# A change to a kernel

A Trainium2 kernel in raw Bass for eight cores. Each change is traced through the code before it is run; then its result is given, and at the end why.

## The inputs

From the reference program:

~~~python
D_MODEL = 1024
BATCH = 8
SEQ = 4096
DEPTH = 2
D_MIX = D_MODEL
D_A = D_MIX // 2
D_B = D_MIX - D_A
CHUNK = 128
H_A = 4
HD_A = D_A // H_A
H_B = 4
HD_B = D_B // H_B
CONV_W = 31
D_FF = 4 * D_MODEL
IN_COLS = 2 * D_A + 2 * D_B
EPS = 1e-6
def setup_inputs(seed: int = 0) -> dict:
    key = jax.random.key(seed)
    ks = jax.random.split(key, 20)
    f32 = jnp.float32
    nrm = lambda k, shape, scale: jax.random.normal(k, shape, f32) * scale
    return {
        "x": jax.random.normal(ks[0], (BATCH, SEQ, D_MODEL), f32),
        "norm1_g": 1.0 + nrm(ks[1], (DEPTH, D_MODEL), 0.05),
        "w_in": nrm(ks[2], (DEPTH, D_MODEL, IN_COLS), D_MODEL ** -0.5),
        "sgu_ln_g": 1.0 + nrm(ks[3], (DEPTH, D_A), 0.05),
        "sgu_ln_b": nrm(ks[4], (DEPTH, D_A), 0.02),
        "sgu_w": nrm(ks[5], (DEPTH, H_A, CHUNK, CHUNK), CHUNK ** -0.5),
        "sgu_b": 1.0 + nrm(ks[6], (DEPTH, H_A, CHUNK), 0.1),
        "conv_w": nrm(ks[7], (DEPTH, CONV_W, D_B), CONV_W ** -0.5),
        "conv_b": nrm(ks[8], (DEPTH, D_B), 0.02),
        "conv_ln_g": 1.0 + nrm(ks[9], (DEPTH, D_B), 0.05),
        "conv_ln_b": nrm(ks[10], (DEPTH, D_B), 0.02),
        "w_out": nrm(ks[11], (DEPTH, D_MIX, D_MODEL), D_MIX ** -0.5),
        "norm2_g": 1.0 + nrm(ks[12], (DEPTH, D_MODEL), 0.05),
        "w_ff1": nrm(ks[13], (DEPTH, D_MODEL, D_FF), D_MODEL ** -0.5),
        "w_ff2": nrm(ks[14], (DEPTH, D_FF, D_MODEL), D_FF ** -0.5),
        "final_g": 1.0 + nrm(ks[15], (D_MODEL,), 0.05),
    }
~~~

## The kernel

This version passes the check below. Parts that the changes do not touch are left out, as marked.

~~~python
import numpy as np
from contextlib import ExitStack
import concourse.bass as bass
import concourse.mybir as mybir
from concourse.bass_utils import run_bass_kernel_spmd
F32 = mybir.dt.float32
BF16 = mybir.dt.bfloat16
AF = mybir.ActivationFunctionType
ALU = mybir.AluOpType
AX = mybir.AxisListType
D = 1024
T = 4096
TB = 1024
# ... lines 14 to 17 left out
KW = 31
PH = 4
NM = TB // PH
NQ = (KW - 1 + PH - 1) // PH + 1
HALO = NQ - 1
NS = NQ * PH
O_G1, O_G2, O_GF, O_SLG, O_SLB, O_CB, O_CG, O_CBE = 0, 16, 32, 40, 48, 56, 88, 120
NPV = 152
T_WS, T_BIAS, T_TAP = 0, 1024, 2048
NPT = 2048 + 32 * NS
LI = 2
SLOTS = 8
FILLS = [("wi", 2), ("wi", 3), ("wi", 1), ("wi", 0)] + [("tap", g) for g in range(4)] + [("wo", 0), ("wo", 1)]
for _q in range(4):
    FILLS += [("w1", _q, 0), ("w1", _q, 1), ("w2", _q, 0), ("w2", _q, 1)]
NFILL = len(FILLS)
FILL_NO = {f: k for k, f in enumerate(FILLS)}
def slot_of(i, *fill):
    return (i * NFILL + FILL_NO[fill]) % SLOTS
def done_with(i, fill):
    kind = fill[0]
# ... lines 39 to 60 left out
class Counts:
# ... lines 62 to 64 left out
    def sem(self, kind):
        if kind not in self.handle:
            self.handle[kind] = self.stack.enter_context(self.nc.semaphore("s_" + kind))
        return self.handle[kind]
    def tick(self, kind, *key, by=1):
        self.value[kind] = self.value.get(kind, 0) + by
        self.now[(kind,) + key] = self.value[kind]
        return self.sem(kind), by
    def dma(self, kind, *key):
        return self.tick(kind, *key, by=16)
class Waits:
    def __init__(self, engine, counts):
        self.engine, self.counts, self.seen = engine, counts, {}
    def wait_ge(self, kind, *key):
        v = self.counts.known.get((kind,) + key)
        if v is None:
            assert not self.counts.known, (kind,) + key
            return
        if self.seen.get(kind, 0) < v:
            self.engine.wait_ge(self.counts.sem(kind), v)
            self.seen[kind] = v
def build_once(known):
    nc = bass.Bass("TRN2", target_bir_lowering=False)
    xT = nc.dram_tensor("xT", [D, T], F32, kind="ExternalInput").ap()
    w_in = nc.dram_tensor("w_in", [2 * D, 2048], F32, kind="ExternalInput").ap()
    w_out = nc.dram_tensor("w_out", [2 * D, D], F32, kind="ExternalInput").ap()
    w_ff1 = nc.dram_tensor("w_ff1", [2 * D, DFF], F32, kind="ExternalInput").ap()
    w_ff2 = nc.dram_tensor("w_ff2", [2 * DFF, D], F32, kind="ExternalInput").ap()
    pv_d = nc.dram_tensor("pv", [128, NPV], F32, kind="ExternalInput").ap()
# ... lines 94 to 101 stand in the diff
        return st.enter_context(nc.sbuf_tensor(name, shape, dt))
    X = sb("X", [128, 8, TB], F32)
    H = sb("H", [128, 8, TB], BF16)
    MIX = sb("MIX", [128, 8, TB], BF16)
    U = sb("U", [128, 4, TB], BF16)
    VN = sb("VN", [128, 8, 512], BF16)
    Fb = sb("F", [128, 2, 8, 512], BF16)
    GP = sb("GP", [128, 4, PH, HALO + NM], BF16)
    TAIL = sb("TAIL", [128, 2, 4, PH, HALO], BF16)
    SIG = sb("SIG", [128, 2, 512], F32)
    RT = sb("RT", [128, 2, 512], F32)
    SQ = sb("SQ", [128, 2, 1024], BF16)
    CS = sb("CS", [128, 2, NM], BF16)
    NSD = sb("NSD", [128, 2, 512], F32)
    W = sb("W", [128, SLOTS, 8, 512], BF16)
    TP8 = sb("TP8", [128, 32, 128], BF16)
    NSF = sb("NSF", [128, 512], F32)
    PV = sb("PV", [128, NPV], F32)
    TAPS = sb("TAPS", [128, 32, NS], BF16)
    MASK = sb("MASK", [128, 32], BF16)
# ... lines 122 to 127 stand in the diff
    CBC = sb("CBC", [128, 32], F32)
    ST = sb("ST", [128, 8, 6], F32)
    MV = sb("MV", [128, 8, 2], F32)
    SDV = sb("SDV", [128, 8], F32)
    RV = sb("RV", [128, 8], F32)
    EPSC = sb("EPSC", [128, 1], F32)
    PSA = st.enter_context(nc.psum_tensor("ps", [128, 4096], F32))
    def bank(b, n=1):
        return PSA[:, b * 512:(b + n) * 512]
    F_f32 = Fb[:].rearrange("p a b c -> p (a b c)").bitcast(F32)
    MIX_f32 = MIX[:].rearrange("p a b -> p (a b)").bitcast(F32)
    X2 = U[:].rearrange("p a b -> p (a b)").rearrange("p (t c) -> p t c", c=512)
    SIGf = SIG[:].rearrange("p a b -> p (a b)")
    NSDf = NSD[:].rearrange("p a b -> p (a b)")
    PT = F_f32[:, 0:NPT]
    NJF = F_f32[:, NPT:NPT + 128]
    def gv(tc):
        return F_f32[:, tc * 512:(tc + 1) * 512]
    def cc_buf(gi):
# ... lines 147 to 154 stand in the diff
        return PV[:, off + i: off + i + 1]
    def xs(dc, tt):
        return X[:, dc, tsl(tt)]
    def ms(dc, tt):
        return MIX_f32[:, dc * 512:(dc + 1) * 512]
    def sqbuf(name, dc):
        return X2[:, dc, :] if name == "u" else VN[:, dc, :]
    def tapflat(slot):
        return W[:, slot, :, :].rearrange("p a b -> p (a b)")
    def mean_ap(gi):
        return RT[:, gi // 2, (gi % 2) * NM:(gi % 2 + 1) * NM]
    relu_slots = [SIG[:, 0, :], SIG[:, 1, :], RT[:, 0, :], RT[:, 1, :]]
    NL = LI * NB
    def place(i):
        return i // LI, i % LI
    def is_last(i):
        return i % LI == LI - 1
# ... lines 172 to 181 left out
    def tensor_program():
        pe, on = nc.tensor, Waits(nc.tensor, C)
# ... lines 184 to 191 left out
        def claim(b, *by):
            if b in emptied:
                on.wait_ge(*emptied[b])
            emptied[b] = by
        def weights_in(i, *fill):
            if i == 0 and fill[0] == "wi" and fill[1] >= 2:
                return
            if fill[0] == "tap":
                if i >= LI:
                    on.wait_ge("tapld%d" % fill[1], i)
                return
            on.wait_ge("w%d" % slot_of(i, *fill), i, fill)
        def norm_sum(i, n, tt, buf):
            b = 6 + tt
            claim(b, "ln", i, n, tt)
            for dc in range(8):
                on.wait_ge("sq", i, n, tt, dc)
                mm = pe.matmul(bank(b), lhsT=ONESB[:], rhs=sqbuf(buf, dc), start=(dc == 0), stop=(dc == 7))
            mm.then_inc(*C.tick("ss", i, n, tt))
        def gated(i, tt, gi):
# ... lines 212 to 216 left out
            if i == 0:
                on.wait_ge("wq%d" % gi, i, 2)
            for dc in range(8):
                on.wait_ge("h", i, "n1", tt, dc)
                pe.matmul(bank(bv), lhsT=W[:, sv, dc, gi * 128:(gi + 1) * 128], rhs=H[:, dc, tsl(tt)],
                          start=(dc == 0), stop=(dc == 7))
            bg = next_bank()
            claim(bg, "tanh", i, tt, gi)
            if i == 0:
                on.wait_ge("wq%d" % gi, i, 3)
            for dc in range(8):
                mm = pe.matmul(bank(bg), lhsT=W[:, sg, dc, gi * 128:(gi + 1) * 128], rhs=H[:, dc, tsl(tt)],
                               start=(dc == 0), stop=(dc == 7))
            mm.then_inc(*C.tick("proj", i, tt, gi))
            proj_banks[(i, tt, gi)] = (bv, bg)
        def v_mm(i, tc):
            s = slot_of(i, "wi", 1)
            weights_in(i, "wi", 1)
            b = next_bank()
            claim(b, "gv", i, tc)
# ... lines 237 to 243 stand in the diff
            s = slot_of(i, "wi", 0)
            weights_in(i, "wi", 0)
            b = next_bank()
            claim(b, "ug", i, cc, tt)
            u_bank[(i, cc, tt)] = b
            for dc in range(8):
                mm = pe.matmul(bank(b), lhsT=W[:, s, dc, cc * 128:(cc + 1) * 128], rhs=H[:, dc, tsl(tt)],
                               start=(dc == 0), stop=(dc == 7))
            mm.then_inc(*C.tick("u", i, cc, tt))
        def conv_mm(i, gi):
            l = i % LI
            tapf = tapflat(slot_of(i, "tap", gi))
            weights_in(i, "tap", gi)
            on.wait_ge("spread%d" % gi, i)
            on.wait_ge("halo", i)
            b0 = 4 + 2 * (gi % 2)
            for a in range(PH):
# ... lines 261 to 267 left out
                for q in range(NQ):
                    lhs = tapf[:, (a * 8 + q) * 128:(a * 8 + q + 1) * 128] if q < 8 else TP8[:, (l * 4 + gi) * 4 + a, :]
                    mm = pe.matmul(o, lhsT=lhs, rhs=GP[:, gi, a, HALO - q:HALO - q + NM],
                                   start=(q == 0), stop=(q == NQ - 1))
            mm.then_inc(*C.tick("conv", i, gi))
# ... lines 273 to 279 left out
        def conv_var(i, pair):
            b = next_bank()
            claim(b, "cln", i, pair)
            var_bank[(i, pair)] = b
            for k in range(2):
                on.wait_ge("csq", i, 2 * pair + k)
                for a in range(PH):
                    mm = pe.matmul(bank(b)[:, k * NM:(k + 1) * NM], lhsT=ONESJ[:],
                                   rhs=SQ[:, k, a * NM:(a + 1) * NM], start=(a == 0), stop=(a == PH - 1))
            mm.then_inc(*C.tick("var", i, pair))
        def sgu_mm(i, h, cg):
# ... lines 291 to 294 left out
            for k in range(4):
                tc = cg * 4 + k
                on.wait_ge("vn", i, tc)
                mm = pe.matmul(bank(b)[:, k * 128:(k + 1) * 128], lhsT=VN[:, tc, h * 128:(h + 1) * 128],
                               rhs=WM[:, l * 4 + h, :], start=True, stop=True)
            mm.then_inc(*C.tick("sgu", i, h, cg))
        def wout_mm(i, tt, dco, b, kcs):
            s = slot_of(i, "wo", dco // 4)
            weights_in(i, "wo", dco // 4)
            for kc in kcs:
                if kc < 4:
                    on.wait_ge("sgu2", i, kc, tt)
                else:
                    on.wait_ge("gather%d" % (kc - 4), i)
                mm = pe.matmul(bank(b), lhsT=W[:, s, kc, (dco % 4) * 128:(dco % 4 + 1) * 128], rhs=mixv(kc, tt),
                               start=(kc == 0), stop=(kc == 7))
            if kcs[-1] == 7:
                mm.then_inc(*C.tick("wout", i, tt, dco))
# ... lines 313 to 317 left out
        def ff1_mm(i, q, tt, hc):
            s = slot_of(i, "w1", q, hc // 4)
            weights_in(i, "w1", q, hc // 4)
            b = next_bank()
            claim(b, "f", i, q, tt, hc)
            ff1_bank[(i, q, tt, hc)] = b
            for dc in range(8):
                on.wait_ge("h", i, "n2", tt, dc)
                mm = pe.matmul(bank(b), lhsT=W[:, s, dc, (hc % 4) * 128:(hc % 4 + 1) * 128], rhs=H[:, dc, tsl(tt)],
                               start=(dc == 0), stop=(dc == 7))
            mm.then_inc(*C.tick("ff1", i, q, tt, hc))
        def ff2_mm(i, q, tt, dco):
            s = slot_of(i, "w2", q, dco // 4)
            weights_in(i, "w2", q, dco // 4)
            b = next_bank()
            claim(b, "xf", i, q, tt, dco)
            ff2_bank[(i, q, tt, dco)] = b
            for hc in range(8):
                on.wait_ge("f", i, q, tt, hc)
# ... lines 337 to 342 stand in the diff
            more, last = has_more(i), is_last(i)
            set_banks([0, 1, 2, 3, 4, 5])
            carry = expand(carry_of(i))
            fol = following(4, len(carry))
            for gi in range(4):
                gated(i, 0, gi)
                for k in fol[gi]:
                    if carry[k][0] == "ss1":
                        norm_sum(i, "n1", 1, "u")
                    if carry[k][0] == "fs":
                        norm_sum(i - 1, "nf", 1, "v")
            for gi in range(4):
# ... lines 355 to 360 stand in the diff
                for hf in range(2):
                    claim(4 - hf, "add")
                    pe.matmul(bank(4 - hf), lhsT=ONESB[:], rhs=WM[:, hf * 4:hf * 4 + 4, :].rearrange("p a t -> p (a t)"),
                              start=True, stop=True).then_inc(*C.tick("wsum", hf))
            set_banks([0, 1, 2, 3])
            if i < LI:
                on.wait_ge("jones")
# ... lines 368 to 376 left out
            conv_var(i, 0)
            conv_mean(i, 2)
            conv_mm(i, 3)
            set_banks([0, 1, 2, 3, 4, 5])
            v_mm(i, 4)
            v_mm(i, 5)
            conv_mean(i, 3)
# ... lines 384 to 391 stand in the diff
            for h in range(4):
                sgu_mm(i, h, 0)
            for cc in range(4):
                u_mm(i, cc, 1)
# ... lines 396 to 399 left out
            for dco in range(6):
                b = next_bank()
                claim(b, "xo", i, 0, dco)
# ... lines 403 to 448 left out
    def scalar_program():
        act, on = nc.scalar, Waits(nc.scalar, C)
        def square(i, n, tt, dc, src, buf):
# ... lines 452 to 459 left out
            if dc == 0:
# ... lines 461 to 465 left out
                else:
                    if n == "n2":
                        on.wait_ge("sgu2", i, 3, 1)
                    elif i > 0:
                        on.wait_ge("ss", *((i - 1, "n2", 1) if tt == 0 else (i, "n1", 0)))
                    elif tt == 1:
                        on.wait_ge("ss", i, "n1", 0)
            act.activation(out=sqbuf(buf, dc), in_=src(dc, tt), func=AF.Square).then_inc(*C.tick("sq", i, n, tt, dc))
        def rstd(i, n, tt, ns, free=None):
# ... lines 475 to 478 left out
            act.activation(out=ns, in_=bank(6 + tt), func=AF.Ln, bias=EPSC[:], scale=1.0 / D).then_inc(*C.tick("ln", i, n, tt))
            on.wait_ge("ln", i, n, tt)
            act.activation(out=ns, in_=ns, func=AF.Exp, scale=-0.5).then_inc(*C.tick("rstd", i, n, tt))
        def rstd1(i, tt):
            rstd(i, "n1", tt, NSD[:, tt, :], ("h", i - 1, "n2", tt, 7) if i else None)
        def rstdf(i, tt):
            free = ("fin", i, 0, 7) if tt else (("fin", i - LI, 1, 7) if i >= LI else None)
            rstd(i, "nf", tt, NSF[:], free)
        def tanh(i, tt, gi):
            on.wait_ge("proj", i, tt, gi)
            if tt == 0 and gi < 2 and i > 0:
                on.wait_ge("f", i - 1, 3, 1, 7)
            elif tt or gi >= 2:
                on.wait_ge("glu", i, *((tt, gi - 2) if gi >= 2 else (0, gi + 2)))
            act.activation(out=SIG[:, gi % 2, :], in_=bank(proj_banks.get((i, tt, gi), (0, 0))[1]), func=AF.Tanh,
                           scale=0.5).then_inc(*C.tick("tanh", i, tt, gi))
        def v_gelu(i, tc):
            on.wait_ge("v", i, tc)
            if i == 0:
                on.wait_ge("add")
                on.wait_ge("wm")
                on.wait_ge("tapcast")
            elif tc == 0:
                on.wait_ge("ff2", i - 1, 3, 1, 7)
            act.activation(out=gv(tc), in_=bank(v_bank.get((i, tc), 0)), func=AF.Gelu).then_inc(*C.tick("gv", i, tc))
        def u_gelu(i, cc, tt):
            on.wait_ge("u", i, cc, tt)
            if cc == 0:
                on.wait_ge("ss", i, "n1", 1)
            act.activation(out=U[:, cc, tsl(tt)], in_=bank(u_bank.get((i, cc, tt), 0)),
                           func=AF.Gelu).then_inc(*C.tick("ug", i, cc, tt))
        def conv_mean(i, gi):
# ... lines 511 to 513 left out
            act.activation(out=mean_ap(gi), in_=bank(m_bank.get((i, gi), 0))[:, 0:NM],
                           func=AF.Identity).then_inc(*C.tick("cmean", i, gi))
        def conv_sq(i, gi):
# ... lines 517 to 519 left out
            elif i > 0:
                on.wait_ge("sgu2", i - 1, 3, 1)
            act.activation(out=SQ[:, gi % 2, :], in_=cc_buf(gi), func=AF.Square).then_inc(*C.tick("csq", i, gi))
        def ln_pair(i, p):
# ... lines 524 to 526 left out
            act.activation(out=RT[:, p, :], in_=bank(var_bank.get((i, p), 0)), func=AF.Ln, bias=EPSC[:],
                           scale=1.0 / 128.0).then_inc(*C.tick("cln", i, p))
            ts = slice(4 * p, 4 * p + 4)
            on.wait_ge("vstat", i, 4 * p + 3)
            act.activation(out=SDV[:, ts], in_=MV[:, ts, 1], func=AF.Ln, bias=EPSC[:],
                           scale=1.0).then_inc(*C.tick("vln", i, p))
            on.wait_ge("cln", i, p)
            act.activation(out=RT[:, p, :], in_=RT[:, p, :], func=AF.Exp, scale=-0.5).then_inc(*C.tick("crstd", i, p))
# ... lines 535 to 537 left out
            act.activation(out=RV[:, ts], in_=SDV[:, ts], func=AF.Exp, scale=-0.5).then_inc(*C.tick("vrstd", i, p))
        def silu(i, gi):
# ... lines 540 to 542 left out
            cc = cc_buf(gi)
# ... lines 544 to 563 left out
        for dc in range(8):
            square(0, "n1", 0, dc, xs, "u")
        rstd1(0, 0)
        for i in range(NL):
            more, last = has_more(i), is_last(i)
# ... lines 569 to 580 left out
            for gi in range(4):
                tanh(i, 1, gi)
# ... lines 583 to 593 left out
            silu(i, 0)
            silu(i, 1)
            conv_mean(i, 3)
            v_gelu(i, 4)
            v_gelu(i, 5)
# ... lines 599 to 609 stand in the diff
                square(i, "n2", 0, dco, xs, "v")
            square(i, "n2", 1, 0, xs, "u")
            n2_rstd(i, 0)
            for dco in range(1, 8):
                square(i, "n2", 1, dco, xs, "u")
            for q in range(3):
# ... lines 616 to 621 left out
                if more and q == 2:
                    for dc in range(8):
                        square(i + 1, "n1", 0, dc, ms, "u")
                    rstd(i + 1, "n1", 0, NSD[:, 0, :], ("h", i, "n2", 0, 7))
# ... lines 626 to 646 left out
            for dco in range(8):
                if last:
                    square(i, "nf", 1, dco, xs, "v")
                else:
                    square(i + 1, "n1", 1, dco, xs, "u")
        rstdf(NL - 1, 1)
    def vector_program():
        dve, on = nc.vector, Waits(nc.vector, C)
        def norm_h(i, n, tt, dc, src):
            l = i % LI
            on.wait_ge("pv", 0)
            on.wait_ge("rstd", i, n, tt)
            if n == "n2":
                on.wait_ge("u", i, 3, tt)
            elif i > 0:
                on.wait_ge("ff1", i - 1, 3, tt, 7)
# ... lines 663 to 671 stand in the diff
            on.wait_ge("rstd", i, "nf", tt)
            on.wait_ge("sq", i, "nf", tt, dc)
            on.wait_ge("xf", i, 3, tt, dc)
            dve.scalar_tensor_tensor(out=xs(dc, tt), in0=xs(dc, tt), scalar=pvc(O_GF, dc), in1=NSF[:], op0=ALU.mult,
                                     op1=ALU.mult).then_inc(*C.tick("fin", i, tt, dc))
        def final_step(i, tt, k):
            if k % 5 < 4:
                final_x(i, tt, (k // 5) * 4 + k % 5)
        def gate(i, tt, gi):
            on.wait_ge("tanh", i, tt, gi)
            if i and not is_last(i):
# ... lines 683 to 690 stand in the diff
            if a < 0:
# ... lines 692 to 712 stand in the diff
                              axis=AX.X).then_inc(*C.tick("cbs"))
        def late_consts():
            on.wait_ge("cbm")
            dve.tensor_tensor(out=CBC[:].rearrange("p (g a) -> p g a", a=PH),
                              in0=PV[:, O_CB:O_CB + 32].rearrange("p (g a) -> p g a", a=PH),
                              in1=bank(5)[:, 0:8].unsqueeze(2).to_broadcast([128, 8, PH]),
                              op=ALU.add).then_inc(*C.tick("cbc"))
            on.wait_ge("wsum", 1)
            for lh in range(8):
                o = dve.scalar_tensor_tensor(out=ADD[:, lh, :], in0=bank(4 - lh // 4)[:, (lh % 4) * 128:(lh % 4 + 1) * 128],
                                             scalar=pvc(O_SLB, lh), in1=PT[:, T_BIAS + lh * 128:T_BIAS + (lh + 1) * 128],
                                             op0=ALU.mult, op1=ALU.add)
            o.then_inc(*C.tick("add"))
        def conv_red(i, gi):
            l, b0 = i % LI, 4 + 2 * (gi % 2)
# ... lines 728 to 732 left out
            dve.tensor_reduce(out=CS[:, gi % 2, :], in_=bank(b0, 2).rearrange("p (a m) -> p m a", a=PH), op=ALU.add,
                              axis=AX.X).then_inc(*C.tick("csum", i, gi))
            dve.tensor_copy(out=TAIL[:, l, gi], in_=GP[:, gi, :, NM:NM + HALO]).then_inc(*C.tick("tail", i, gi))
        def conv_evac(i, gi):
# ... lines 737 to 740 left out
            elif gi == 0:
                on.wait_ge("wout", i - 1, 1, 7)
                if not is_last(i):
                    on.wait_ge("h", i, "n1", 1, 7)
            if gi == 2:
                on.wait_ge("glu", i, 1, 3)
            if gi == 3:
                on.wait_ge("h", i, "n1", 1, 7)
            cc = cc_buf(gi)
# ... lines 750 to 755 left out
        def conv_norm(i, gi):
# ... lines 757 to 760 left out
            dve.tensor_tensor(out=c3, in0=c3, in1=rs, op=ALU.mult).then_inc(*C.tick("cnorm", i, gi))
# ... lines 762 to 768 left out
        def v_norm(i, tc):
# ... lines 770 to 774 left out
            dve.tensor_scalar(out=VN[:, tc, :], in0=gv(tc), scalar1=MV[:, tc, 0:1], scalar2=RV[:, tc:tc + 1],
                              op0=ALU.subtract, op1=ALU.mult).then_inc(*C.tick("vn", i, tc))
        def sgu(i, h, cg):
            l = i % LI
            k = (cg * 4 + h) % 2
            on.wait_ge("sgu", i, h, cg)
            on.wait_ge("add")
            on.wait_ge("var", i, 1)
            if cg * 4 + h >= 2:
                p = cg * 4 + h - 2
                on.wait_ge("sgu2", i, p % 4, p // 4)
            tmp = SQ[:, k, 0:512]
            dve.scalar_tensor_tensor(out=tmp.rearrange("p (i t) -> p i t", i=4),
                                     in0=bank(sgu_bank.get((i, h, cg), 0)).rearrange("p (i t) -> p i t", i=4),
                                     scalar=pvc(O_SLG, l * 4 + h),
                                     in1=ADD[:, l * 4 + h, :].unsqueeze(1).to_broadcast([128, 4, 128]),
                                     op0=ALU.mult, op1=ALU.add).then_inc(*C.tick("sgu1", i, h, cg))
# ... lines 792 to 799 stand in the diff
                on.wait_ge("x%d" % dco, i, tt)
            else:
                on.wait_ge("sq", i, "n1", tt, dco)
            dve.tensor_tensor(out=xs(dco, tt), in0=bank(wout_bank.get((i, tt, dco), 0)), in1=xs(dco, tt),
                              op=ALU.add).then_inc(*C.tick("xo", i, tt, dco))
        def ff1_mul(i, q, tt, hc):
            on.wait_ge("relu", i, q, tt, hc)
            if q:
                on.wait_ge("ff2", i, q - 1, tt, 7)
            else:
                on.wait_ge("vn", i, 7)
            dve.tensor_tensor(out=Fb[:, tt, hc, :], in0=bank(ff1_bank.get((i, q, tt, hc), 0)),
                              in1=relu_slots[(q * 16 + tt * 8 + hc) % 4], op=ALU.mult).then_inc(*C.tick("f", i, q, tt, hc))
        def ff2_add(i, q, tt, dco):
# ... lines 814 to 816 left out
                on.wait_ge("h", i, "n2", tt, dco)
            else:
                on.wait_ge("xf", i, q - 1, tt, dco)
            dve.tensor_tensor(out=xs(dco, tt), in0=bank(ff2_bank.get((i, q, tt, dco), 0)), in1=xs(dco, tt),
# ... lines 821 to 837 stand in the diff
            nb, l = place(i)
            more, last = has_more(i), is_last(i)
            on.wait_ge("tailzero")
            for gi in range(4):
# ... lines 842 to 844 left out
                if i >= LI:
                    on.wait_ge("tail", i - LI, gi)
            dve.tensor_copy(out=GP[:, :, :, 0:HALO], in_=TAIL[:, l]).then_inc(*C.tick("halo", i))
            carry = expand(carry_of(i))
            fol = following(4, len(carry))
            for gi in range(4):
                gate(i, 0, gi)
                for k in fol[gi]:
                    what, dc = carry[k]
                    if what == "h1":
                        norm_h(i, "n1", 1, dc, xs)
# ... lines 856 to 927 left out
            for hc in range(8):
                ff1_mul(i, 3, 1, hc)
                for j in fol[hc]:
# ... lines 931 to 933 left out
                    elif what == "h0":
                        norm_h(i + 1, "n1", 0, k, xs)
            for dco in range(8):
                ff2_add(i, 3, 1, dco)
                if more:
                    norm_h(i + 1, "n1", 1, dco, ms)
        for k in range(10):
            final_step(NL - 1, 1, k)
    def pool_program():
        gp, on = nc.gpsimd, Waits(nc.gpsimd, C)
        src_of = {
            "wi": lambda l, f: w_in[l * D:(l + 1) * D, f[1] * 512:(f[1] + 1) * 512],
            "wo": lambda l, f: w_out[l * D:(l + 1) * D, f[1] * 512:(f[1] + 1) * 512],
            "w1": lambda l, f: w_ff1[l * D:(l + 1) * D, f[1] * 1024 + f[2] * 512:f[1] * 1024 + f[2] * 512 + 512],
# ... lines 948 to 964 stand in the diff
                if fill[0] == "tap":
                    continue
                s = slot_of(i, *fill)
                src = src_of[fill[0]](l, fill).rearrange("(kc p) c -> p kc c", p=128)
                if i == 0 and fill[0] == "wi" and fill[1] >= 2:
                    if fill[1] == 2:
                        continue
                    for q in range(4):
                        for c2 in (3, 2):
                            src = src_of["wi"](0, ("wi", c2)).rearrange("(kc p) c -> p kc c", p=128)
                            gp.dma_start(out=W[:, slot_of(0, "wi", c2), :, q * 128:(q + 1) * 128],
                                         in_=src[:, :, q * 128:(q + 1) * 128]).then_inc(*C.dma("wq%d" % q, 0, c2))
                            if c2 == 3:
                                C.now[("wq%d" % q, 0, 3)] = 32
                    continue
# ... lines 980 to 985 stand in the diff
    def sync_program():
        sp, on = nc.sync, Waits(nc.sync, C)
        def x_load(i, tt, dc):
            nb = i // LI
            if i > 0:
                on.wait_ge("out%d%d" % (tt, dc // 4), i - 1)
            t0 = nb * TB + tt * 512
            sp.dma_start(out=xs(dc, tt), in_=xT[dc * 128:(dc + 1) * 128, t0:t0 + 512]).then_inc(*C.dma("x%d" % dc, i, tt))
        def x_ahead(i, tt, dc):
            nb = i // LI
            t0 = nb * TB + tt * 512
            if tt == 0:
                on.wait_ge("wout", i - 1, 1, 7)
            else:
                on.wait_ge("h", i, "n1", 0, dc)
# ... lines 1001 to 1026 stand in the diff
            on.wait_ge("fin", i, tt, hf * 4 + 3)
            dst = outT.rearrange("(dc p) t -> p dc t", p=128)[:, hf * 4:hf * 4 + 4, c0:c0 + 512]
            sp.dma_start(out=dst, in_=X[:, hf * 4:hf * 4 + 4, tsl(tt)]).then_inc(*C.dma("out%d%d" % (tt, hf), i))
        for dc in range(8):
            x_load(0, 0, dc)
        sp.dma_start(out=PV[:], in_=pv_d).then_inc(*C.dma("pv", 0))
        for dc in range(8):
            x_load(0, 1, dc)
        sp.dma_start(out=PT, in_=pt_d).then_inc(*C.dma("pt", 0))
        for i in range(NL):
            more = has_more(i)
            if i >= LI:
                for gi in range(4):
                    on.wait_ge(*slot_before(i, "tap", gi))
                    on.wait_ge("tapst%d" % gi, i % LI)
                    s = slot_of(i, "tap", gi)
                    sp.dma_start(out=tapflat(s), in_=tapd[(i % LI) * 4 + gi]).then_inc(*C.dma("tapld%d" % gi, i))
            if i >= LI and i % LI == 0:
# ... lines 1045 to 1048 left out
            for gi in range(4):
# ... lines 1050 to 1052 left out
                if i < LI:
                    on.wait_ge("taps", i, gi, PH - 1)
                    sp.dma_start(out=tapd[(i % LI) * 4 + gi],
                                 in_=tapflat(slot_of(i, "tap", gi))).then_inc(*C.dma("tapst%d" % gi, i))
            spread_in(i, 3)
# ... lines 1058 to 1063 stand in the diff
            gather_in(i, 1)
            gather_out(i, 2)
# ... lines 1066 to 1074 stand in the diff
                for hf in range(2):
                    out_store(i, 0, hf)
        for hf in range(2):
            out_store(NL - 1, 1, hf)
        for tt in range(2):
            for hf in range(2):
                on.wait_ge("out%d%d" % (tt, hf), NL - 1)
    proj_banks, v_bank, u_bank, m_bank, var_bank = {}, {}, {}, {}, {}
    sgu_bank, wout_bank, ff1_bank, ff2_bank = {}, {}, {}, {}
# ... lines 1084 to 1095 left out
def prep_shared(inp):
    f = lambda a: np.ascontiguousarray(np.asarray(a, dtype=np.float32))
    pv = np.zeros((128, NPV), np.float32)
    pv[:, O_G1:O_G1 + 16] = f(inp["norm1_g"]).reshape(2, 8, 128).transpose(2, 0, 1).reshape(128, 16)
    pv[:, O_G2:O_G2 + 16] = f(inp["norm2_g"]).reshape(2, 8, 128).transpose(2, 0, 1).reshape(128, 16)
    pv[:, O_GF:O_GF + 8] = f(inp["final_g"]).reshape(8, 128).T
# ... lines 1102 to 1118 stand in the diff
        "w_out": f(inp["w_out"]).reshape(2 * D, D),
        "w_ff1": f(inp["w_ff1"]).reshape(2 * D, DFF),
        "w_ff2": f(inp["w_ff2"]).reshape(2 * DFF, D),
        "pv": pv,
        "pt": pt,
    }
_CACHE = {}
def kernel(**inputs):
    x = np.asarray(inputs["x"], dtype=np.float32)
    B = x.shape[0]
    shared = prep_shared(inputs)
    if "prog" not in _CACHE:
        _CACHE["prog"] = build_program()
    nc = _CACHE["prog"]
    in_maps = []
    for b in range(B):
        m = dict(shared)
        m["xT"] = np.ascontiguousarray(x[b].reshape(T // 512, 128, PH, D).transpose(3, 0, 2, 1).reshape(D, T))
        in_maps.append(m)
    res = run_bass_kernel_spmd(nc, in_maps, core_ids=list(range(B)))
    out = np.empty((B, T, D), np.float32)
    for b in range(B):
        o = np.asarray(res.results[b]["outT"]).reshape(D, T // 512, PH, 128)
        out[b] = o.transpose(1, 3, 2, 0).reshape(T, D)
    return out
~~~

## The check

Each version is built for the chip and then run in the instruction-level simulator with its race detector on. The run must end, and the outputs must be finite and agree with the reference within bounds. A version can fail by a data race, a semaphore race, a deadlock, NaN or inf, wrong values, a read of memory that it has not written, or a refusal by the build. The simulator fills memory that was never written with NaN and refuses most reads of bytes that still belong to an earlier tile. The race detector takes semaphore waits and drains, with what follows from them, as order. Queue order serves between TensorE's matmuls and transposes, except in the row-tile case below; on another engine it does not order a compute instruction's write after an earlier compute instruction's read, whatever the distance. It also counts as data races, when nothing orders them, two engines on one PSUM bank and 32-partition quadrant, reads included; two matmuls from different row tiles of one tiling mode into one bank and quadrant; and two Pool instructions in which different Q7 cores both read or both write the same 16 partitions, the cores being counted from each operand's start partition. A wait on an engine's compute instruction covers its earlier compute instructions. Most reads of SBUF or PSUM bytes last written under another tensor's name are refused, padding included.

## Change 1, to the kernel above

~~~diff
--- before.py
+++ after.py
@@ -94,8 +94,9 @@
     pt_d = nc.dram_tensor("pt", [128, NPT], F32, kind="ExternalInput").ap()
     outT = nc.dram_tensor("outT", [D, T], F32, kind="ExternalOutput").ap()
     tapd = nc.dram_tensor("tapd", [8, 128, 4096], BF16, kind="Internal").ap()
-    spd = nc.dram_tensor("spd", [4, 128, TB], BF16, kind="Internal").ap()
-    gad = nc.dram_tensor("gad", [4, 128, TB], BF16, kind="Internal").ap()
+    spd = nc.dram_tensor("spd", [4, PH, 128, NM], BF16, kind="Internal").ap()
+    gad = nc.dram_tensor("gad", [4, PH, 128, NM], BF16, kind="Internal").ap()
+    wbd = nc.dram_tensor("wbd", [LI, NFILL, 128, 4096], BF16, kind="Internal").ap()
     st = ExitStack()
     C = Counts(nc, st, known)
     def sb(name, shape, dt):
@@ -122,6 +123,7 @@
     WM = sb("WM", [128, 8, 128], BF16)
     ADD = sb("ADD", [128, 8, 128], F32)
     ONESB = sb("ONESB", [128, 128], BF16)
+    SEL = sb("SEL", [128, 128], BF16)
     ONESJ = sb("ONESJ", [128, 128], BF16)
     NEGJ = sb("NEGJ", [128, 128], BF16)
     CBS = sb("CBS", [128, 8], F32)
@@ -147,8 +149,8 @@
         return (MIX_f32[:, 0:1024], MIX_f32[:, 1024:2048], SIGf, NSDf)[gi]
     def tsl(tt):
         return slice(tt * 512, (tt + 1) * 512)
-    def byphase(ap):
-        return ap.rearrange("p (m j) -> p j m", j=PH)
+    def chunk_of(ap, c):
+        return ap.rearrange("p (j c m) -> p j c m", j=PH, c=4)[:, :, c, :]
     def mixv(kc, tt):
         return MIX[:, kc, :].rearrange("p (j m) -> p j m", j=PH)[:, :, tt * 128:(tt + 1) * 128]
     def pvc(off, i):
@@ -237,7 +239,7 @@
             v_bank[(i, tc)] = b
             for dc in range(8):
                 on.wait_ge("h", i, "n1", tc // 4, dc)
-                mm = pe.matmul(bank(b), lhsT=H[:, dc, tc * 128:(tc + 1) * 128], rhs=W[:, s, dc, :],
+                mm = pe.matmul(bank(b), lhsT=chunk_of(H[:, dc, tsl(tc // 4)], tc % 4), rhs=W[:, s, dc, :],
                                start=(dc == 0), stop=(dc == 7))
             mm.then_inc(*C.tick("v", i, tc))
         def u_mm(i, cc, tt):
@@ -337,6 +339,9 @@
                 mm = pe.matmul(bank(b), lhsT=W[:, s, hc, (dco % 4) * 128:(dco % 4 + 1) * 128], rhs=Fb[:, tt, hc, :],
                                start=(hc == 0), stop=(hc == 7))
             mm.then_inc(*C.tick("ff2", i, q, tt, dco))
+        on.wait_ge("sel")
+        claim(0, "jones")
+        pe.matmul(bank(0)[:, 0:128], lhsT=SEL[:], rhs=SEL[:], start=True, stop=True).then_inc(*C.tick("selmm"))
         on.wait_ge("ones")
         norm_sum(0, "n1", 0, "u")
         for i in range(NL):
@@ -355,6 +360,7 @@
                 gated(i, 1, gi)
             if i == 0:
                 on.wait_ge("cbs")
+                on.wait_ge("njf")
                 claim(5, "cbc")
                 pe.matmul(bank(5)[:, 0:8], lhsT=NJF, rhs=CBS[:], start=True, stop=True).then_inc(*C.tick("cbm"))
                 on.wait_ge("wm")
@@ -384,8 +390,8 @@
             v_mm(i, 6)
             v_mm(i, 7)
             u_mm(i, 0, 0)
+            conv_var(i, 1)
             u_mm(i, 1, 0)
-            conv_var(i, 1)
             u_mm(i, 2, 0)
             u_mm(i, 3, 0)
             set_banks([6, 7, 0, 1, 2, 3, 4, 5])
@@ -599,11 +605,12 @@
             conv_sq(i, 3)
             v_gelu(i, 6)
             v_gelu(i, 7)
-            for cc in range(4):
-                u_gelu(i, cc, 0)
+            u_gelu(i, 0, 0)
             ln_pair(i, 1)
             silu(i, 2)
             silu(i, 3)
+            for cc in range(1, 4):
+                u_gelu(i, cc, 0)
             for cc in range(4):
                 u_gelu(i, cc, 1)
             for dco in range(8):
@@ -663,9 +670,6 @@
             if src is ms:
                 on.wait_ge("xm%d" % dc, i, tt)
             ho, ns, xa = H[:, dc, tsl(tt)], NSD[:, tt, :], src(dc, tt)
-            if n == "n1":
-                ho = byphase(ho)
-                xa, ns = (t.rearrange("p (j m) -> p j m", j=PH) for t in (xa, ns))
             dve.scalar_tensor_tensor(out=ho, in0=xa, scalar=pvc(O_G1 if n == "n1" else O_G2, l * 8 + dc), in1=ns,
                                      op0=ALU.mult, op1=ALU.mult).then_inc(*C.tick("h", i, n, tt, dc))
         def final_x(i, tt, dc):
@@ -683,8 +687,9 @@
                 on.wait_ge("h", i, "n1", 1, 7)
             if i and is_last(i):
                 on.wait_ge("wout", i - 1, 1, 7)
-            dve.scalar_tensor_tensor(out=mixv(4 + gi, tt), in0=byphase(SIG[:, gi % 2, :]), scalar=1.0,
-                                     in1=byphase(bank(proj_banks.get((i, tt, gi), (0, 0))[0])), op0=ALU.add,
+            dve.scalar_tensor_tensor(out=mixv(4 + gi, tt), in0=SIG[:, gi % 2, :].rearrange("p (j m) -> p j m", j=PH),
+                                     scalar=1.0, in1=bank(proj_banks.get((i, tt, gi), (0, 0))[0]).rearrange(
+                                         "p (j m) -> p j m", j=PH), op0=ALU.add,
                                      op1=ALU.mult).then_inc(*C.tick("glu", i, tt, gi))
         def taps(i, k):
             l, gi, a = i % LI, k // 5, k % 5 - 1
@@ -692,21 +697,26 @@
                 lg = l * 16 + gi * 4
                 on.wait_ge("mask")
                 on.wait_ge("tapcast")
-                dve.tensor_tensor(out=TP8[:, lg:lg + 4, :].rearrange("p g (s c) -> p g s c", c=32),
-                                  in0=TAPS[:, lg:lg + 4, 32:36].unsqueeze(3).to_broadcast([128, 4, 4, 32]),
-                                  in1=MASK[:].unsqueeze(1).unsqueeze(1).to_broadcast([128, 4, 4, 32]),
+                dve.tensor_tensor(out=TP8[:, lg:lg + 4, :].rearrange("p g (c s) -> p g c s", c=32),
+                                  in0=TAPS[:, lg:lg + 4, 32:36].unsqueeze(2).to_broadcast([128, 4, 32, 4]),
+                                  in1=MASK[:].unsqueeze(1).unsqueeze(3).to_broadcast([128, 4, 32, 4]),
                                   op=ALU.mult).then_inc(*C.tick("tap8", i, gi))
                 return
             before = slot_before(i, "tap", gi)
             if before is not None:
                 on.wait_ge(*before)
+                n = i * NFILL + FILL_NO[("tap", gi)] - SLOTS
+                on.wait_ge("ws%d" % slot_of(i, "tap", gi), n)
             lg = l * 4 + gi
-            out = tapflat(slot_of(i, "tap", gi))[:, a * 1024:(a + 1) * 1024].rearrange("p (s c) -> p s c", c=32)
-            dve.tensor_tensor(out=out, in0=TAPS[:, lg * 4 + a, 0:32].unsqueeze(2).to_broadcast([128, 32, 32]),
-                              in1=MASK[:].unsqueeze(1).to_broadcast([128, 32, 32]),
+            out = tapflat(slot_of(i, "tap", gi))[:, a * 1024:(a + 1) * 1024].rearrange("p (q c s) -> p q c s", c=32, s=PH)
+            dve.tensor_tensor(out=out, in0=TAPS[:, lg * 4 + a, 0:32].rearrange("p (q s) -> p q s", s=PH).unsqueeze(2)
+                              .to_broadcast([128, 8, 32, PH]),
+                              in1=MASK[:].unsqueeze(1).unsqueeze(3).to_broadcast([128, 8, 32, PH]),
                               op=ALU.mult).then_inc(*C.tick("taps", i, gi, a))
         def cast_taps():
             on.wait_ge("pt", 0)
+            dve.tensor_scalar(out=NJF, in0=ONESJ[:], scalar1=-1.0 / 128, scalar2=None,
+                              op0=ALU.mult).then_inc(*C.tick("njf"))
             dve.tensor_copy(out=TAPS[:].rearrange("p a s -> p (a s)"),
                             in_=PT[:, T_TAP:T_TAP + 32 * NS]).then_inc(*C.tick("tapcast"))
             dve.tensor_reduce(out=CBS[:], in_=PV[:, O_CB:O_CB + 32].rearrange("p (g a) -> p g a", a=PH), op=ALU.add,
@@ -792,8 +802,9 @@
             on.wait_ge("sgu1", i, h, cg)
             on.wait_ge("ug", i, h, cg)
             on.wait_ge("silu", i, 1)
-            dve.tensor_tensor(out=mixv(h, cg), in0=byphase(tmp), in1=byphase(U[:, h, tsl(cg)]),
-                              op=ALU.mult).then_inc(*C.tick("sgu2", i, h, cg))
+            dve.tensor_tensor(out=mixv(h, cg).rearrange("p j (c m) -> p j c m", c=4),
+                              in0=tmp.rearrange("p (c j m) -> p j c m", c=4, j=PH),
+                              in1=U[:, h, tsl(cg)].rearrange("p (j c m) -> p j c m", c=4, j=PH), op=ALU.mult).then_inc(*C.tick("sgu2", i, h, cg))
         def wout_add(i, tt, dco):
             on.wait_ge("wout", i, tt, dco)
             if i % LI == 0:
@@ -821,17 +832,9 @@
                               op=ALU.add).then_inc(*C.tick("xf", i, q, tt, dco))
         dve.memset(ONESB[:], 1.0).then_inc(*C.tick("ones"))
         dve.memset(EPSC[:], EPS).then_inc(*C.tick("eps"))
+        on.wait_ge("selmm")
         for t, v in ((ONESJ[:], 1.0), (NEGJ[:], -1.0 / 128)):
-            dve.memset(t, 0.0).then_inc(*C.tick("jz", v))
-            on.wait_ge("jz", v)
-            for j in range(PH):
-                o = dve.memset(t[32 * j:32 * j + 32, 32 * j:32 * j + 32], v)
-            o.then_inc(*C.tick("jones"))
-        dve.memset(NJF, 0.0).then_inc(*C.tick("jz", 2))
-        on.wait_ge("jz", 2)
-        for j in range(PH):
-            o = dve.memset(NJF[32 * j:32 * j + 32, 32 * j:32 * j + 32], -1.0 / 128)
-        o.then_inc(*C.tick("jones"))
+            dve.tensor_scalar(out=t, in0=bank(0)[:, 0:128], scalar1=v, scalar2=None, op0=ALU.mult).then_inc(*C.tick("jones"))
         for dc in range(8):
             norm_h(0, "n1", 0, dc, xs)
         for i in range(NL):
@@ -948,17 +951,27 @@
             "w2": lambda l, f: w_ff2[l * DFF + f[1] * 1024:l * DFF + (f[1] + 1) * 1024, f[2] * 512:(f[2] + 1) * 512],
         }
         def consts():
-            gp.memset(MASK[:], 0.0).then_inc(*C.tick("mz", 0))
-            for j in range(PH):
-                on.wait_ge("mz", j)
-                o = gp.affine_select(out=MASK[:], in_=MASK[:], pattern=[[-1, 32]], compare_op=ALU.not_equal, fill=0.5,
-                                     base=-32 * j, channel_multiplier=1)
-                o.then_inc(*(C.tick("mz", j + 1) if j < PH - 1 else C.tick("mask")))
+            gp.memset(MASK[:], 0.5).then_inc(*C.tick("mz", 0))
+            on.wait_ge("mz", 0)
+            gp.affine_select(out=MASK[:], in_=MASK[:], pattern=[[-PH, 32]], compare_op=ALU.is_ge, fill=0.0, base=0,
+                             channel_multiplier=1).then_inc(*C.tick("mz", 1))
+            on.wait_ge("mz", 1)
+            gp.affine_select(out=MASK[:], in_=MASK[:], pattern=[[PH, 32]], compare_op=ALU.is_ge, fill=0.0, base=PH - 1,
+                             channel_multiplier=-1).then_inc(*C.tick("mask"))
             gp.memset(TAIL[:], 0.0).then_inc(*C.tick("tailzero"))
             on.wait_ge("pt", 0)
-            gp.affine_select(out=WM[:], in_=PT[:, T_WS:T_WS + 1024].rearrange("p (a t) -> p a t", a=8),
-                             pattern=[[0, 8], [1, 128]], compare_op=ALU.is_ge, fill=0.0, base=0,
-                             channel_multiplier=-1).then_inc(*C.tick("wm"))
+            for j in range(PH):
+                rows = slice(32 * j, 32 * j + 32)
+                w = gp.affine_select(out=WM[rows].rearrange("p a (j m) -> p a j m", j=PH),
+                                     in_=PT[rows, T_WS:T_WS + 1024].rearrange("p (a j m) -> p a j m", a=8, j=PH),
+                                     pattern=[[0, 8], [1, PH], [PH, 32]], compare_op=ALU.is_ge, fill=0.0, base=-j,
+                                     channel_multiplier=-PH)
+            w.then_inc(*C.tick("wm"))
+        gp.memset(SEL[:], 0.0).then_inc(*C.tick("sz"))
+        on.wait_ge("sz")
+        gp.affine_select(out=SEL[:].rearrange("p (c j) -> p c j", j=PH), in_=SEL[:].rearrange("p (c j) -> p c j", j=PH),
+                         pattern=[[0, 32], [1, PH]], compare_op=ALU.not_equal, fill=1.0, base=0,
+                         channel_multiplier=-1).then_inc(*C.tick("sel"))
         for i in range(NL):
             l = i % LI
             for fill in FILLS:
@@ -980,6 +993,13 @@
                 before = slot_before(i, *fill)
                 if before is not None:
                     on.wait_ge(*before)
+                n = i * NFILL + FILL_NO[fill] - SLOTS
+                if 0 <= n < LI * NFILL and FILLS[n % NFILL][0] != "tap":
+                    on.wait_ge("ws%d" % s, n)
+                if i >= LI:
+                    on.wait_ge("ws%d" % slot_of(l, *fill), l * NFILL + FILL_NO[fill])
+                    gp.dma_start(out=tapflat(s), in_=wbd[l, FILL_NO[fill]]).then_inc(*C.dma("w%d" % s, i, fill))
+                    continue
                 gp.dma_start(out=W[:, s, :, :], in_=src).then_inc(*C.dma("w%d" % s, i, fill))
                 if i == 0 and fill == ("wi", 0):
                     consts()
@@ -1001,26 +1021,31 @@
             sp.dma_start(out=ms(dc, tt), in_=xT[dc * 128:(dc + 1) * 128, t0:t0 + 512]).then_inc(*C.dma("xm%d" % dc, i, tt))
         def spread_out(i, gi):
             on.wait_ge("glu", i, 1, gi)
-            sp.dma_start(out=spd[gi], in_=MIX[:, 4 + gi, :]).then_inc(*C.dma("sout%d" % gi, i))
+            sp.dma_start(out=spd[gi].rearrange("a (c j) m -> (a c) (j m)", j=PH),
+                         in_=MIX[:, 4 + gi, :]).then_inc(*C.dma("sout%d" % gi, i))
         def spread_in(i, gi):
             on.wait_ge("sout%d" % gi, i)
             if i > 0:
                 on.wait_ge("gout%d" % gi, i - 1)
                 on.wait_ge("conv", i - 1, gi)
-            src = spd[gi].rearrange("(a c) (j m) -> j c a m", a=PH, j=PH)
-            for j in range(PH):
-                sp.dma_start(out=GP[32 * j:32 * j + 32, gi, :, HALO:HALO + NM],
-                             in_=src[j]).then_inc(*C.dma("spread%d" % gi, i))
+            sp.dma_start(out=GP[:, gi, :, HALO:HALO + NM],
+                         in_=spd[gi].rearrange("a p m -> p a m")).then_inc(*C.dma("spread%d" % gi, i))
         def gather_out(i, gi):
             on.wait_ge("silu", i, gi)
-            sp.dma_start(out=gad[gi].rearrange("p (a m) -> p a m", a=PH),
+            sp.dma_start(out=gad[gi].rearrange("a p m -> p a m"),
                          in_=GP[:, gi, :, HALO:HALO + NM]).then_inc(*C.dma("gout%d" % gi, i))
         def gather_in(i, gi):
             on.wait_ge("gout%d" % gi, i)
-            src = gad[gi].rearrange("(j c) (a m) -> a c j m", j=PH, a=PH)
-            for a in range(PH):
-                sp.dma_start(out=MIX[32 * a:32 * a + 32, 4 + gi, :].rearrange("p (j m) -> p j m", j=PH),
-                             in_=src[a]).then_inc(*C.dma("gather%d" % gi, i))
+            sp.dma_start(out=MIX[:, 4 + gi, :],
+                         in_=gad[gi].rearrange("a (c j) m -> (a c) (j m)", j=PH)).then_inc(*C.dma("gather%d" % gi, i))
+        def keep(i, *fill):
+            n, s = i * NFILL + FILL_NO[fill], slot_of(i, *fill)
+            if i == 0 and fill[0] == "wi" and fill[1] >= 2:
+                for q in range(4):
+                    on.wait_ge("wq%d" % q, 0, fill[1])
+            else:
+                on.wait_ge("w%d" % s, i, fill)
+            sp.dma_start(out=wbd[i, FILL_NO[fill]], in_=tapflat(s)).then_inc(*C.dma("ws%d" % s, n))
         def out_store(i, tt, hf):
             nb = i // LI
             c0 = nb * TB + tt * 512
@@ -1058,6 +1083,9 @@
             if i >= LI and i % LI == 0:
                 for dc in range(8):
                     x_load(i, 1, dc)
+            if i < LI:
+                for cg in (2, 3, 1, 0):
+                    keep(i, "wi", cg)
             gather_out(i, 0)
             gather_out(i, 1)
             gather_in(i, 0)
@@ -1066,9 +1094,21 @@
             gather_out(i, 3)
             gather_in(i, 2)
             gather_in(i, 3)
+            if i < LI:
+                keep(i, "wo", 0)
+                keep(i, "wo", 1)
+                for q in range(4):
+                    for k in range(2):
+                        keep(i, "w1", q, k)
+                    for k in range(2):
+                        keep(i, "w2", q, k)
+                    if q == 0 and more:
+                        for dc in range(8):
+                            x_ahead(i + 1, 0, dc)
             if more:
-                for dc in range(8):
-                    x_ahead(i + 1, 0, dc)
+                if i >= LI:
+                    for dc in range(8):
+                        x_ahead(i + 1, 0, dc)
                 for dc in range(8):
                     x_ahead(i + 1, 1, dc)
             if is_last(i):
@@ -1102,17 +1142,18 @@
     pv[:, O_SLG:O_SLG + 8] = f(inp["sgu_ln_g"]).reshape(8, 128).T
     pv[:, O_SLB:O_SLB + 8] = f(inp["sgu_ln_b"]).reshape(8, 128).T
     def phase(a):
-        return np.tile(f(a).reshape(32, 32).T, (PH, 1))
+        return np.repeat(f(a).reshape(32, 32).T, PH, axis=0)
     pv[:, O_CB:O_CB + 32] = phase(inp["conv_b"])
     pv[:, O_CG:O_CG + 32] = phase(inp["conv_ln_g"])
     pv[:, O_CBE:O_CBE + 32] = phase(inp["conv_ln_b"])
     pt = np.zeros((128, NPT), np.float32)
-    pt[:, T_WS:T_WS + 1024] = f(inp["sgu_w"]).transpose(3, 0, 1, 2).reshape(128, 1024)
-    pt[:, T_BIAS:T_BIAS + 1024] = np.broadcast_to(f(inp["sgu_b"]).reshape(1, 1024), (128, 1024))
+    order = np.arange(128).reshape(32, PH).T.reshape(128)
+    pt[:, T_WS:T_WS + 1024] = f(inp["sgu_w"])[:, :, order][:, :, :, order].transpose(3, 0, 1, 2).reshape(128, 1024)
+    pt[:, T_BIAS:T_BIAS + 1024] = np.broadcast_to(f(inp["sgu_b"])[:, :, order].reshape(1, 1024), (128, 1024))
     cw = f(inp["conv_w"]).reshape(2, KW, 16, 32)
-    tp = np.zeros((PH, 32, 2, 16, NS), np.float32)
+    tp = np.zeros((32, PH, 2, 16, NS), np.float32)
     for j in range(PH):
-        tp[j, :, :, :, j:j + KW] = cw[:, ::-1].transpose(3, 0, 2, 1)
+        tp[:, j, :, :, j:j + KW] = cw[:, ::-1].transpose(3, 0, 2, 1)
     pt[:, T_TAP:] = tp.reshape(128, 32 * NS)
     return {
         "w_in": f(inp["w_in"]).reshape(2 * D, 2048),
~~~

### Trace

1. Hunks in order.
- DRAM: `spd`/`gad` reshaped to [4,4,128,256]; `wbd` added.
- `SEL` [128,128] BF16 added (256 bytes per partition).
- `byphase` replaced by `chunk_of`; `v_mm` lhsT becomes a [128,4,32] view of H.
- PE start: `selmm` into bank 0; a new wait on `njf` before `cbm`; `conv_var(i,1)` moved one place up.
- ACT: `ln_pair(1)` and silu 2, 3 move before `u_gelu` 1..3.
- DVE: `norm_h`, `gate`, `taps`, `cast_taps` (NJF), `sgu`, and the ONESJ/NEGJ setup.
- Pool: MASK, WM in four 32-row pieces, SEL, waits on `ws`, reloads from `wbd`.
- SP: spread and gather become one DMA each; `keep` stores W slots to `wbd` with `ws%d`; `x_ahead` moves.
- Host: `np.repeat`, `order`, `tp`.

2. Partition order. Does every user agree on p = 4c+j? `spd[gi].rearrange("a (c j) m -> (a c) (j m)")` has a-step 32768 = 32·1024, so (a c) merges, and GP[4c+j, a, m] receives MIX[32a+c, 256j+m]. MASK keeps 0 <= p-4c' <= 3. The tap output is (q c s) with column 4c'+s, host `tp` is [c, j], and `np.repeat` gives row 4c+j. All agree.

3. SEL. The affine value is j-p, filled with 1 where it is 0, so only partitions 0..3 carry ones. SEL^T·SEL is 1 where a%4 == b%4, which is the sum over c for one j. ONESJ and NEGJ are then right. PE waits `sel`, DVE waits `selmm`, and the next claim of bank 0 waits `jones` (value 2). Pool issues SEL first, so no cycle appears here.

4. NJF reads ONESJ on DVE without its own wait. Is that ordered? The first `gated(0,0,0)` takes banks from `[0,...]`; claiming bank 0 waits `jones`, then proj, tanh and `gate` on DVE follow. The printed start of the vector program calls no `cast_taps` before that gate; its call site is left out. The write at F_f32[3200:3328] is read by `cbm` behind `njf`, and `gv` waits `add`, which follows `cbm`.

5. Time order. H in n1 now has columns 128j+m. `chunk_of` gives tokens in order 32j+m', which equals `order[32j+m'] = 4m'+j`. The WM piece j has value -j + j_t + 4m_t - 4m_s, so t >= s is kept. The bias uses the same order. `sgu2` reads tmp as (c j m) and U as (j c m), and writes mixv split into (c m): all three are [128,4,4,32], three free dims, as the old TP8 write also had. Values match the old meaning.

6. Reordered ACT/PE. With banks 0..5 and `conv_mean` taking one, `conv_var(i,1)` moves to bank 0 (behind `gv` 4) and `u_mm(1,0)` to bank 1 (behind `gv` 5). The claims carry the release keys. ACT needs `cnorm` from DVE before `u_gelu` 1..3; the DVE order there is left out, so nothing is concluded from it.

7. WM pieces on Pool. The piece for rows 32..63 starts at partition 32, so its cores count from 0, while `gp.memset(TAIL[:], 0.0)` wrote partitions 32..47 with core 2. Between them stands only `on.wait_ge("pt", 0)`, which does not wait for `tailzero`. The Trainium skill's GPSIMD page says consecutive Pool instructions are no barrier between Q7 cores. The bytes differ (TAIL against WM), but the check's rule is stated by partitions, so this is a possible data race.

8. Slots and `ws`. NFILL = 26, SLOTS = 8, LI = 2. `keep(i, ...)` for i = 0, 1 reads a slot by DMA and ticks `ws%d` with n = 26i + FILL_NO. Who overwrites a slot afterwards, and does each wait?
- Pool fills: `if 0 <= n < LI * NFILL ...: on.wait_ge("ws%d" % s, n)`. First trip that waits: fill 8 (wo 0) waits n = 0 in slot 0. Middle: fill 34 (i=1, wo 0) has n = 26 (wi 2) in slot 2. Last: i=2, wi 0, fill 55, has n = 47. Covered.
- DVE taps at i=1: fills 30..33, n = 22..25, and `on.wait_ge("ws%d" ..., n)` covers them.
- SP tap loads at i >= 2: fills 56..59, predecessors 48..51.

9. The third writer. At i=2 fill ("tap",0) is 2·26+4 = 56, slot 0. Its predecessor 48 is 26+22, that is ("w1",3,0) of i=1, also slot 0. `keep(1,"w1",3,0)` issues `sp.dma_start(out=wbd[i, FILL_NO[fill]], in_=tapflat(s))`, reading slot 0 and incrementing `ws0`. Then SP at i=2 runs `on.wait_ge(*slot_before(i, "tap", gi))`, `on.wait_ge("tapst%d" % gi, i % LI)` and `sp.dma_start(out=tapflat(s), in_=tapd[...])`, writing slot 0. The new `ws` waits sit beside `slot_before` in the other two writers, but this loop got none. The same holds for gi = 1..3: slots 1..3, n = 49..51.

10. Could another wait order it? After the last keeps, SP waits only in `x_ahead` (`h` keys) and `out_store` (`fin`), which come from compute and do not follow from `ws0` for n = 48. Pool would wait on n = 48..51 for fills 56..59, but those are taps and it hits `continue`. Its i=2 wi fills wait n = 44..47, slots 4..7, besides earlier stores of i=0. The reload wait for l=1, n = 48 comes only in i = 3. `slot_before` is left out, but taps and the Pool fills add a separate `ws` wait next to it. So it concerns consumption.

11. Is the shared SP queue an order? The DMA page of the Trainium skill says nothing orders DMAs across the 16 engines and that the completion semaphore is the ordering available. Read and write both cover all 128 partitions of one slot, and NL = 8 with NB = 4 makes i=2 real. The pair is unordered.

12. Deadlock by `keep`? Pool fill 8 waits for `keep(0,"wi",2)`, which SP issues after `spread_in(0,3)`, needing only glu and the sout DMA. `x_ahead(i+1,0)` follows the q=0 keeps, ahead of its use at q == 2. No cycle shows in the printed lines.

13. Weighing. The layout change is consistent. The slot 0..3 store against the tap reload of i=2 lacks a wait on every schedule; the Pool partition pieces may be reported even earlier, and would be the same class. A build objection to the three-dim lhsT stays a small doubt. The forecast is a data race.

Verdict before the run: it fails with a data race (chance of passing: 6 in 100).

### Result

The version was refused by the build.

~~~text
AssertionError: matmul: the stationary operand (lhsT) lowers to [[8192, 128], [128, 4], [1, 32]], which must be a [K, M] pattern with exactly one free dimension (got 3 dims including the partition dim); slice or rearrange lhsT so its free dims merge (the compiler back end: "RHS AP can only have one free dimension")
  line 1133, in build_program: _, counts = build_once({})
  line 1125, in build_once: tensor_program()
  line 375, in tensor_program: v_mm(i, 0)
  line 242, in v_mm: mm = pe.matmul(bank(b), lhsT=chunk_of(H[:, dc, tsl(tc // 4)], tc % 4), rhs=W[:, s, dc, :],
~~~

## Trying a fix

The message refuses `v_mm`'s lhsT: steps [128, 4] and [1, 32] beside partition pattern [8192, 128]. The change leaves n1 H as 128j + m, so `chunk_of` picks four runs of 32, 128 apart, which never merge; the old slice was one contiguous run of 128. One repair makes each chunk contiguous in H while keeping token order 32j + m'. `norm_h` can store H as (c j m), in four two-free-dim pieces; `gate` then restores phase order, and `sgu` reads U as (c j m). Four matmuls with 32 output partitions would also do, but lean on column tiles that the kernel never uses. Two orderings that steps 7 and 9 name are closed as well: Pool cores between `TAIL` and `WM`, and the `ws` stores before the tap reload.

~~~diff
--- before.py
+++ after.py
@@ -240,5 +240,5 @@
             for dc in range(8):
                 on.wait_ge("h", i, "n1", tc // 4, dc)
-                mm = pe.matmul(bank(b), lhsT=chunk_of(H[:, dc, tsl(tc // 4)], tc % 4), rhs=W[:, s, dc, :],
+                mm = pe.matmul(bank(b), lhsT=H[:, dc, tc * 128:(tc + 1) * 128], rhs=W[:, s, dc, :],
                                start=(dc == 0), stop=(dc == 7))
             mm.then_inc(*C.tick("v", i, tc))
@@ -671,4 +671,11 @@
                 on.wait_ge("xm%d" % dc, i, tt)
             ho, ns, xa = H[:, dc, tsl(tt)], NSD[:, tt, :], src(dc, tt)
+            if n == "n1":
+                for c in range(4):
+                    o = dve.scalar_tensor_tensor(out=ho[:, c * 128:(c + 1) * 128].rearrange("p (j m) -> p j m", j=PH),
+                                                 in0=chunk_of(xa, c), scalar=pvc(O_G1, l * 8 + dc), in1=chunk_of(ns, c),
+                                                 op0=ALU.mult, op1=ALU.mult)
+                o.then_inc(*C.tick("h", i, n, tt, dc))
+                return
             dve.scalar_tensor_tensor(out=ho, in0=xa, scalar=pvc(O_G1 if n == "n1" else O_G2, l * 8 + dc), in1=ns,
                                      op0=ALU.mult, op1=ALU.mult).then_inc(*C.tick("h", i, n, tt, dc))
@@ -688,8 +695,12 @@
             if i and is_last(i):
                 on.wait_ge("wout", i - 1, 1, 7)
-            dve.scalar_tensor_tensor(out=mixv(4 + gi, tt), in0=SIG[:, gi % 2, :].rearrange("p (j m) -> p j m", j=PH),
-                                     scalar=1.0, in1=bank(proj_banks.get((i, tt, gi), (0, 0))[0]).rearrange(
-                                         "p (j m) -> p j m", j=PH), op0=ALU.add,
-                                     op1=ALU.mult).then_inc(*C.tick("glu", i, tt, gi))
+            pb = bank(proj_banks.get((i, tt, gi), (0, 0))[0])
+            for c in range(4):
+                o = dve.scalar_tensor_tensor(out=mixv(4 + gi, tt)[:, :, c * 32:(c + 1) * 32],
+                                             in0=SIG[:, gi % 2, c * 128:(c + 1) * 128].rearrange("p (j m) -> p j m", j=PH),
+                                             scalar=1.0,
+                                             in1=pb[:, c * 128:(c + 1) * 128].rearrange("p (j m) -> p j m", j=PH),
+                                             op0=ALU.add, op1=ALU.mult)
+            o.then_inc(*C.tick("glu", i, tt, gi))
         def taps(i, k):
             l, gi, a = i % LI, k // 5, k % 5 - 1
@@ -805,5 +816,5 @@
             dve.tensor_tensor(out=mixv(h, cg).rearrange("p j (c m) -> p j c m", c=4),
                               in0=tmp.rearrange("p (c j m) -> p j c m", c=4, j=PH),
-                              in1=U[:, h, tsl(cg)].rearrange("p (j c m) -> p j c m", c=4, j=PH), op=ALU.mult).then_inc(*C.tick("sgu2", i, h, cg))
+                              in1=U[:, h, tsl(cg)].rearrange("p (c j m) -> p j c m", c=4, j=PH), op=ALU.mult).then_inc(*C.tick("sgu2", i, h, cg))
         def wout_add(i, tt, dco):
             on.wait_ge("wout", i, tt, dco)
@@ -960,4 +971,5 @@
                              channel_multiplier=-1).then_inc(*C.tick("mask"))
             gp.memset(TAIL[:], 0.0).then_inc(*C.tick("tailzero"))
+            on.wait_ge("tailzero")
             on.wait_ge("pt", 0)
             for j in range(PH):
@@ -1066,4 +1078,7 @@
                     on.wait_ge("tapst%d" % gi, i % LI)
                     s = slot_of(i, "tap", gi)
+                    n = i * NFILL + FILL_NO[("tap", gi)] - SLOTS
+                    if n < LI * NFILL:
+                        on.wait_ge("ws%d" % s, n)
                     sp.dma_start(out=tapflat(s), in_=tapd[(i % LI) * 4 + gi]).then_inc(*C.dma("tapld%d" % gi, i))
             if i >= LI and i % LI == 0:
~~~

The stationary slice is again one run of 128, and every split vector instruction has two free dims, with its count on the last piece. H, SIG and U agree on (c j m), while MIX and X stay in phase order. The added waits use existing keys, n = 48 to 51, and follow their stores on SP, so no cycle shows. What remains is a fault the build hid: the moved ACT order, or an operand of `sgu` with three free dims. Chance of passing: 66 in 100.

The patched version passed the check.

The pass confirms that the build takes the one-run slice and that values agree with (c j m) in H; it was not run on a chip. The patch cures the fault and keeps the new partition order and DRAM layouts. It stores n1 H as (c j m) instead of in phase order, and each n1 `norm_h` and each `gate` becomes four vector instructions. The waits on `tailzero` and `ws` may be more order than needed. "column tiles that the kernel never uses" holds for the printed matmuls only, since parts of the tensor program, such as lines 273 to 279, are left out.

## Why change 1 failed

The rule that decides the case comes from the build's own message: a matmul's stationary operand must have exactly one free dimension once its free dims have merged. Here the two do not merge, since the outer step, 128, is not the inner step times the inner count, 32. Before the change, `byphase` in `norm_h` stored H in time order, so the plain 128-column slice in `v_mm` already held one chunk.

On a chip. The build refuses this version, so no program exists and nothing reaches a chip.

The trace in hindsight. Step 1 recorded that "`v_mm` lhsT becomes a [128,4,32] view of H", step 5 tested only its token order, and step 13 left its legality as "a small doubt". No step formed the strides. Every `lhsT` printed in the earlier kernel has one free dimension; in the printed matmuls a pattern with more, such as `mixv(kc, tt)`, stands only as `rhs`.

Steps 9 to 11 called the store and the tap reload unordered, and step 13 forecast a data race. The build refused the version first, so that was the wrong class. Step 11 also left out that within one ring a later packet's write comes after an earlier packet's read. Both transfers are issued from SP and cover the same 128 by 4096 slot, so "The pair is unordered" did not follow from the missing wait alone. The patched version adds the `ws` wait, so its pass does not show whether the pair was ordered without it.

Step 7's Pool suspicion had a sound basis: core 2 writes partitions 32..47 of `TAIL`, and core 0 of the piece starting at 32 writes the same partitions of `WM`. The patched version puts `on.wait_ge("tailzero")` between them. Whether the detector would have reported that pair without the wait was not run.

Step 12 was wrong to say "needing only glu and the sout DMA": when `i < LI`, SP also passes `on.wait_ge("taps", i, gi, PH - 1)` before `spread_in(i, 3)`. The patched version keeps that order and ends, so no deadlock came of it.

To carry over. When a layout change turns a matmul's `lhsT` from a plain slice into a rearranged view, write out its [step, count] pairs and check that the free dimensions merge into one. Correct token order does not make the operand legal.
